# A change to a kernel

A Trainium2 kernel in raw Bass. Each change is traced through the code before it is run; then its result is given, and at the end why.

## The inputs

From the reference program:

~~~python
D_MODEL = 1024
BATCH = 1
SEQ = 256
DEPTH = 1
CHUNK = 64
EPS = 1e-6
GLA_HEADS = 4
GLA_DK = 128
GLA_DV = 128
GLA_LOWRANK = 16
GLA_TAU = 16.0
GLA_QK = GLA_HEADS * GLA_DK
GLA_V = GLA_HEADS * GLA_DV
SGU_GROUPS = 4
SGU_GROUP_DIM = 128
SGU_BLOCK = 128
SGU_W = SGU_GROUPS * SGU_GROUP_DIM
PEER_HEADS = 8
PEER_DKEY = 256
PEER_NKEYS = 128
PEER_TOPK = 16
PEER_EXPERTS = PEER_NKEYS * PEER_NKEYS
PEER_TOKEN_BLOCK = 128
IN_COLS = (GLA_QK, GLA_QK, GLA_V, GLA_V, GLA_LOWRANK, SGU_W, SGU_W, D_MODEL, D_MODEL)
IN_WIDTH = sum(IN_COLS)
GRID_W = 64
CTX_LEN = 256
RET_HEADS = 4
RET_DK = 256
RET_DV = 512
RET_CHUNK = 128
FOURIER_GROUPS = 4
FOURIER_DG = 256
D_FF = 2816
ROPE_BASE = 10000.0
N_MOD = 9
RET_QK = RET_HEADS * RET_DK
RET_V = RET_HEADS * RET_DV
FOURIER_W = FOURIER_GROUPS * FOURIER_DG
IN_COLS_2 = 2 * RET_QK + 2 * RET_V + FOURIER_W + 2 * D_MODEL
_drawn_inputs = setup_inputs
def setup_inputs(seed=0):
    out = dict(first_inputs(seed))
    for name, value in second_inputs(seed + 1).items():
        if name != "x":
            out[name + "_2"] = value
    return out
def setup_inputs(seed=0):
    import zlib
    import numpy as np
    out = dict(_drawn_inputs(seed))
    spreads = {}
    factors = {'gla_norm_g': 3.865,
     'sgu_ln_g': 6.014,
     'sgu_ln_b': 6.093,
     'sgu_b': 3.85,
     'final_g': 2.771,
     'c_ctx_2': 3.789,
     'b_ada_2': 3.154,
     'norm_ffn1_2': 8.0,
     'norm_mix_2': 8.0,
     'ret_gn_w_2': 25.823,
     'norm_ffn2_2': 31.095,
     'norm_final_2': 8.103}
    for name, (base, spread) in spreads.items():
        noise = np.random.default_rng([zlib.crc32(name.encode()), seed]).standard_normal(out[name].shape)
        drawn = base * np.exp(spread * noise) if base else spread * noise
        out[name] = __import__('jax').numpy.asarray(drawn.astype(out[name].dtype))
    for name, factor in factors.items():
        out[name] = (out[name] * factor).astype(out[name].dtype)
    return out
~~~

## The kernel

This version passes the check below. Parts that the changes do not touch are left out, as marked.

~~~python
import concourse.bass as bass
from concourse import mybir
from contextlib import ExitStack
F32 = mybir.dt.float32
F32R = mybir.dt.float32r
U32 = mybir.dt.uint32
ACT = mybir.ActivationFunctionType
ALU = mybir.AluOpType
AXX = mybir.AxisListType.X
P = 128
D = 1024
KB = D // P
T = 256
TT = T // P
EPS = 1e-6
HEADS = 4
CHUNK = 64
NCK = T // CHUNK
TAU = 16.0
PEER_HEADS, TOPK, NKEYS = 8, 16, 128
# ... lines 21 to 26 left out
N_MOD = 9
MODB = N_MOD * KB
PRE = 32
# ... lines 30 to 36 stand in the diff
    ("feat", 28),
    ("branch", 8),
    ("wout", 8),
    ("wq", 16),
    ("pre", PRE),
    ("ada", MODB),
# ... lines 43 to 51 left out
C0, _n = {}, 0
for _name, _count in ORDER:
# ... lines 54 to 59 stand in the diff
                      ("ffn2", 8), ("gn", 16), ("bada", MODB)]:
    COLS[_name] = _n
    _n += _count
NCOLS = _n
N_GLA, N_PEER, N_CTX1, N_FINAL, N_FFN1, N_MIX, N_CTXMIX, N_FFN2 = range(8)
SPLIT_NORM = {n: i for i, n in enumerate((N_GLA, N_PEER, N_CTX1, N_FFN1, N_MIX, N_CTXMIX, N_FFN2))}
# ... lines 66 to 74 stand in the diff
    def __init__(self, eng, sem, spacer=None):
        self.eng, self.sem, self.spacer, self.n, self.it, self.per = eng, sem, spacer, 0, None, 0
    def link(self, ins):
        self.n += 1
        ins.then_inc(self.sem, 1)
        self.eng.wait_ge(self.sem, at(self.n, self.per, self.it))
# ... lines 81 to 83 left out
        self.it, self.per, self.start = it, per, self.n
# ... lines 85 to 87 left out
        self.it, self.per = None, 0
# ... lines 89 to 94 left out
def build(nc, a, out):
    ctx = ExitStack()
    with ctx:
# ... lines 98 to 100 left out
        def sb(name, shape, offset=None, dt=F32):
            size = 4
            for d in shape[1:]:
                size *= d
            if offset is None:
                offset = place[0]
            place[0] = offset + (size + 31) // 32 * 32
            return nc.alloc_sbuf_tensor_at(name, shape, dt, offset=base + offset)
        RAW = sb("RAW", [P, 4, 1024], 0)
# ... lines 110 to 112 left out
        XHL = sb("XHL", [P, 2, KB, T], dt=F32R)
        XH, XL = XHL[:, 0, :, :], XHL[:, 1, :, :]
        AHP = place[0]
# ... lines 116 to 118 left out
        G = sb("G", [P, NKEYS, T])
        CL = sb("CL", [P, NCOLS])
        MOD = sb("MOD", [P, MODB, 2])
        SCG = sb("SCG", [P, 3, KB, 2])
        GH = sb("GH", [P, 2, KB, 2])
        ONES = sb("ONES", [P, P])
        IDP = sb("IDP", [P, P])
        EPSC = sb("EPSC", [P, 1])
        LGD = sb("LGD", [P, 4, 8])
        CS2 = sb("CS2", [P, KB, 2])
        CS = sb("CS", [P, KB, 32])
# ... lines 130 to 176 left out
        SEL = sb("SEL", [P, 3, TT, PEER_HEADS, TOPK])
        GSUM = sb("GSUM", [P, TT, PEER_HEADS])
        IOTA16 = sb("IOTA16", [P, TOPK], dt=U32)
# ... lines 180 to 188 stand in the diff
        XL2 = sb("XL2", [P, KB * 2 * T], dt=F32R)
        R2 = place[0]
# ... lines 191 to 243 left out
        ps = ctx.enter_context(nc.psum_tensor("ps", [P, 8, 512], F32))
# ... lines 245 to 251 left out
        landed = [s[f"raw_landed{j}"] for j in range(4)]
        hi_ready = s["hi_ready"]
# ... lines 254 to 262 stand in the diff
        U_WQ = U_WOUT + 8
        U_PRE = U_WQ + 16
        U_GATES = U_PRE + PRE
# ... lines 266 to 270 left out
        def _(sp):
            def load(slot, c, count=0):
                sp.dma_start(RAW[:, slot, :], a["wstream"][c]).then_inc(landed[slot], 16)
            sp.dma_start(H[:, :, :], a["xT"]).then_inc(s["x_landed"], 16)
            sp.dma_start(CL[:, :], a["cols"]).then_inc(s["cols_landed"], 16)
            for c in range(4):
                load(c, c)
            for dst, name in ((WA2[:, :], "wa2b"), (UM[:, :], "umat"),
                              (BONES[:, :], "bones"), (WST[:, :, :], "wsT"), (BS[:, :], "bs"),
                              (LNG[:, :], "lng"), (LNB[:, :], "lnb"),
# ... lines 281 to 296 stand in the diff
                    load((ADA_END + 4 + j) % 4, it * 4 + (ADA_END + 4 + j))
            for tt, half, ready, n in ((0, 0, "out_act", 1), (0, 1, "out_act", 2), (1, 1, "out_dve", 1), (1, 0, "out_act", 3)):
                d = slice(half * 512, half * 512 + 512)
                sp.wait_ge(s[ready], n)
                sp.dma_start(out[:, tt, d], Y1[:, tt, d]).then_inc(s["out_written"], 16)
            sp.wait_ge(s["out_written"], 64)
        @block.gpsimd
        def _(pool):
            for n, (dst, value) in enumerate(((ONES, 1.0), (EPSC, EPS), (ALR, 1.0))):
                pool.memset(dst[:, :], value).then_inc(s["pool_consts"], 1)
# ... lines 307 to 323 stand in the diff
            pool.dma_start(HX[:, :, T:2 * T], a["ctxT"]).then_inc(s["ctx_landed"], 16)
            pool.dma_start(IDENT2[:, :], a["ident"]).then_inc(s["tables_landed"], 16)
# ... lines 326 to 336 left out
            for half in range(2):
                d = slice(half * 512, half * 512 + 512)
                pool.wait_ge(s["y_gated"], half + 1)
                pool.tensor_tensor(HXT[:, 0, d], Y1[:, 0, d], HXT[:, 0, d], ALU.add).then_inc(s["y_sum0"], 1)
# ... lines 341 to 345 left out
        def _(act):
            step = Tally(act, s["act_step"])
            def split_hi(c, it=None, n=0):
                slot = c % 4
                act.wait_ge(landed[slot], at(16 * (c // 4 + 1), 4 * n, it))
                if c >= 4:
                    act.wait_ge(chunk_done, at(c - 3, n, it))
                act.activation(WH[:, slot, :], RAW[:, slot, :], ACT.Copy).then_inc(hi_ready, 1)
            def norm_square(n, k, src, tmp):
                act.activation(tmp[:, k, :], src[:, k, :], ACT.Square).then_inc(s["norm_sq"], 1)
            def norm_root(n, rms):
                act.wait_ge(s["norm_sum"], n + 1)
                act.activation(rms, ps[:, NORM_BANK[n], 0:T], ACT.Sqrt, bias=EPSC[:, 0:1],
                               scale=1.0 / D).then_inc(s["norm_rms"], 1)
# ... lines 360 to 375 left out
            act.wait_ge(s["pool_consts"], 3)
# ... lines 377 to 383 left out
            for c in range(0, 13):
                split_hi(c + 2)
                if c in (4, 8, 12):
                    n = c // 4 - 1
                    act.wait_ge(chunk_done, c + 1)
                    act.activation((KT, VT, SV)[n][:, :, :], ps[:, 4 + 2 * (n % 2):6 + 2 * (n % 2), :],
# ... lines 390 to 399 stand in the diff
                elif round_ == 2:
                    act.wait_ge(s["suffix_ready"], 1)
                    act.activation(EXS[:, :, :], ps[:, 6:8, :], ACT.Exp).then_inc(s["exs_ready"], 1)
                    act.activation(DEC[:, :, :], ps[:, 4, 0:16].rearrange("p (h c) -> p h c", h=HEADS),
                                   ACT.Exp).then_inc(s["exs_ready"], 1)
                elif round_ == 4:
                    act.wait_ge(s["o_ready"], 1)
                    o_ps = ps[:, 4:6, :].rearrange("p b (h t) -> p (b h) t", t=T)
                    act.activation(OG[:, :, :], o_ps, ACT.Copy, scale=float(P) ** -0.5).then_inc(s["og_ready"], 1)
                    act.activation(SQ2[:, :, :], o_ps, ACT.Square, scale=float(P) ** -0.5).then_inc(s["og_sq"], 1)
                elif round_ == 5:
                    act.wait_ge(s["og_sum"], 1)
                    act.activation(RMS2[:, :, :], ps[:, 6:8, :].rearrange("p b (h t) -> p (b h) t", t=T), ACT.Sqrt,
                                   bias=EPSC[:, 0:1], scale=1.0 / P).then_inc(s["og_rms"], 1)
            for n, func in enumerate((ACT.Copy, ACT.Silu, ACT.Gelu_apprx_tanh) + 4 * (ACT.Sigmoid,)):
                for j in range(4):
                    c = C0["feat"] + 4 * n + j
# ... lines 417 to 422 stand in the diff
                        act.wait_ge(s["ya_ready"], 1)
                        act.activation(MH[:, 0:4, :], OG[:, :, :], ACT.Copy).then_inc(s["y_hi"], 1)
            act.wait_ge(s["yb_ready"], 1)
            act.activation(MH[:, 4:8, :], PROJ[:, 8:12, :], ACT.Copy).then_inc(s["y_hi"], 1)
            def merged_hi(m):
                act.wait_ge(s["mg_ready"], m + 1)
                act.activation(XH[:, m, :], MG[:, m, :], ACT.Copy).then_inc(s["m_hi"], 1)
# ... lines 430 to 438 left out
            def query(c, j, it):
                act.wait_ge(chunk_done, at(c + 1, 4, it))
                act.wait_ge(s["scores_ready"], at(j + 1, 4, it))
                act.activation(QT[:, j, :], ps[:, (U_WQ + j) % 4, 0:T], ACT.Copy).then_inc(ring_evac, 1)
            def scores(i, j, it):
                act.wait_ge(s["scores_ready"], at(j + 5, 4, it) if it is not None else i + 5)
                dst = SC[:, bass.ds(it * 4 + j, 1), :, :] if it is not None else SC[:, i:i + 1, :, :]
                act.activation(dst, ps[:, 4 + j, 0:2 * P].rearrange("p (o a k) -> p o a k", o=1, a=TT),
                               ACT.Copy).then_inc(s["sc_ready"], 1)
            act.sem_inc(s["sc_ready"], 4)
# ... lines 449 to 455 left out
            for j in range(4):
                c = C0["wq"] + 12 + j
                split_hi(c + 2)
                act.wait_ge(chunk_done, c + 1)
                act.wait_ge(s["scores_ready"], 13 + j)
                act.activation(QT[:, j, :], ps[:, (U_WQ + j) % 4, 0:T], ACT.Copy).then_inc(ring_evac, 1)
                if j:
# ... lines 463 to 478 stand in the diff
                if i == 20:
                    act.wait_ge(s["vals_ready"], 1)
                    act.activation(VAL[:, :, :, :], VAL[:, :, :, :], ACT.Exp).then_inc(s["val_exp"], 1)
# ... lines 482 to 502 stand in the diff
                    act.wait_ge(chunk_done, at(PC + 2 + i - 2 + 1, 4, it))
                src = G[:, PRE_ROW + i, :] if it is None else G[:, bass.ds(it * 4 + (PRE_ROW + i), 1), :]
                dst = AH[:, i % 2, :] if it is None else AH[:, i % 2, :].unsqueeze(1)
                act.activation(dst, src, ACT.Copy).then_inc(s["a_hi"], 1)
            def expert_hi(e, it=None):
                act.wait_ge(s["gated_ready"], at(e + 1, 4, it))
                act.wait_ge(chunk_done, at(PQ + 3 + 2 * (e - 2) + 1, 8, it) if e >= 2 else PQ + e + 1)
# ... lines 510 to 516 stand in the diff
            act.wait_ge(chunk_done, PC + 1)
            act.activation(ps[:, 0, 0:T], ps[:, 0, 0:T], ACT.Gelu_apprx_tanh).then_inc(s["gelu_ready"], 1)
            split_hi(PC + 4)
            pre_hi(1)
            with act.Fori(0, PRE // 4 - 1) as it:
# ... lines 522 to 530 left out
            def up_rest(e, it=None):
                act.wait_ge(chunk_done, at(PQ + 2 * (e - 1) + 1, 8, it))
                act.activation(UT[:, e % 2, :], ps[:, e % 4, T:2 * T], ACT.Copy).then_inc(s["up_half"], 1)
            def pair(e, it=None):
# ... lines 535 to 539 left out
                else:
                    act.wait_ge(chunk_done, PC + 2)
# ... lines 542 to 571 left out
            act.activation(POUT[:, 0, :].rearrange("p (h d) -> p h d", h=2), ps[:, 4:6, :], ACT.Copy).then_inc(s["pout_act"], 1)
# ... lines 573 to 575 left out
            def ffn(n, up, down, width):
                def up_block(f, i0, it=None, ahead=True):
# ... lines 578 to 582 left out
                    act.activation(TA[:, f, 0:width], ps[:, 2 * f, 0:width],
                                   ACT.Silu).then_inc(s["ffn_silu"], 1)
                    act.wait_ge(s["ffn_prod"], at(n * FF + i0 + f + 3, 2, it))
                    dst = HIDH[:, bass.ds(it * 2 + (i0 + f), 1), 0:width] if it is not None else HIDH[:, i0 + f:i0 + f + 1, 0:width]
                    act.activation(dst, HT[:, f, 0:width].unsqueeze(1), ACT.Copy).then_inc(s["ffn_hi"], 1)
# ... lines 588 to 672 left out
            with act.Fori(0, 2) as it:
                for j in range(4):
# ... lines 675 to 677 left out
                    act.activation(XH2_8[:, bass.ds(it * 4 + j, 1), :], MG2[:, bass.ds(it * 4 + j, 1), :],
                                   ACT.Copy).then_inc(s["m2_hi"], 1)
# ... lines 680 to 685 left out
            act.activation(HXT[:, 0, :].rearrange("p (h d) -> p h d", h=2), ps[:, 4:6, :], ACT.Copy).then_inc(s["hxt_act"], 1)
# ... lines 687 to 693 left out
            def root(tt):
                act.wait_ge(s["y_squared"], 2 * tt + 2)
                act.wait_ge(s["y_bias"], tt + 1)
                act.activation(SROOT[:, tt, :], SSUM[:, tt, 1:2], ACT.Sqrt, bias=SBIAS[:, tt, :],
                               scale=1.0 / D).then_inc(s["y_root"], 1)
            def scaled(tt, half):
# ... lines 700 to 702 left out
                act.activation(Y1[:, tt, d], Y1[:, tt, d], ACT.Copy, scale=SROOT[:, tt, :]).then_inc(s["out_act"], 1)
# ... lines 704 to 713 left out
        def _(dve):
            step = Tally(dve, s["dve_step"], s["dve_spacer"])
            def split_lo(c, it=None, n=0):
                slot = c % 4
                dve.wait_ge(hi_ready, at(split_index(c) + 1, n, it))
                dve.tensor_tensor(WL[:, slot, :], RAW[:, slot, :], WH[:, slot, :].bitcast(F32),
                                  ALU.subtract).then_inc(lo_ready, 1)
# ... lines 721 to 746 left out
            for c in range(0, 13):
                split_lo(c + 2)
                if c == 0:
                    dve.wait_ge(s["pool_consts"], 4)
                    dve.wait_ge(chunk_done, 1)
                    dve.tensor_copy(ALR[0:16, :], ps[0:16, 3, 0:T]).then_inc(ring_evac, U_FEAT)
            def glu(round_, j):
# ... lines 754 to 761 left out
                elif (round_, j) == (0, 3):
# ... lines 763 to 768 stand in the diff
                    for tt in range(TT):
                        ins = dve.tensor_scalar(SV[:, tt, :], SV[:, tt, :], MV[:, tt, 0:1], MV[:, tt, 1:2],
                                                ALU.subtract, ALU.mult)
                    step.link(ins)
                elif (round_, j) == (1, 2):
                    dve.wait_ge(s["const_landed"], 16 * 11)
# ... lines 775 to 820 left out
            dve.tensor_tensor(ML[:, 0:4, :], OG[:, :, :], MH[:, 0:4, :].bitcast(F32), ALU.subtract).then_inc(s["y_lo"], 1)
            dve.wait_ge(s["yb_ready"], 1)
            dve.wait_ge(s["y_hi"], 2)
            dve.tensor_tensor(ML[:, 4:8, :], PROJ[:, 8:12, :], MH[:, 4:8, :].bitcast(F32),
                              ALU.subtract).then_inc(s["y_lo"], 1)
            gates = PROJ[:, 12:28, :].rearrange("p (b m) t -> p b m t", b=2)
            def merged_lo(m):
                dve.wait_ge(s["m_hi"], m + 1)
                dve.tensor_tensor(XL[:, m, :], MG[:, m, :], XH[:, m, :].bitcast(F32),
                                  ALU.subtract).then_inc(s["m_lo"], 1)
            for m in range(KB):
# ... lines 832 to 836 left out
                dve.tensor_tensor(MG[:, m, :], TMPM[:, 0, :], TMPM[:, 1, :], ALU.add).then_inc(s["mg_ready"], 1)
# ... lines 838 to 841 left out
            with dve.Fori(0, 2) as it:
                for j in range(4):
# ... lines 844 to 846 left out
                    dve.tensor_tensor(H[:, m, :], ps[:, (U_WOUT + j) % 4, 0:T].unsqueeze(1), H[:, m, :],
                                      ALU.add).then_inc(ring_evac, 1)
            norm(N_PEER, H, TMP8, RMS[:, :], XH, XL, lambda k: col("norm2", k))
            def top(heads):
                lists = [(u, 2 * h + side, side, tt) for u, h in enumerate(heads) for side in range(2) for tt in range(TT)]
                sums = [(u, h, tt) for u, h in enumerate(heads) for tt in range(TT)]
                dve.wait_ge(s["sc_ready"], 2 * heads[-1] + 2 + 4)
# ... lines 854 to 897 left out
            dve.wait_ge(s["iota_ready"], 1)
# ... lines 899 to 919 left out
            for sd in range(2):
                for tt in range(TT):
                    step.link(dve.tensor_tensor(EQ[:, :, :, :], IAU[:, sd, tt, :, :].unsqueeze(3).to_broadcast(big),
                                                IF[:, sd, tt, :, :].unsqueeze(2).to_broadcast(big), ALU.bitwise_xor))
                    step.link(dve.tensor_reduce(SEL[:, sd, tt, :, :], EQ[:, :, :, :], AXX, ALU.min))
            dve.wait_ge(s["val_exp"], 1)
            step.link(dve.tensor_reduce(GSUM[:, :, :], VAL[:, :, :, :], AXX, ALU.add))
            step.link(dve.reciprocal(GSUM[:, :, :], GSUM[:, :, :]))
            for tt in range(TT):
# ... lines 929 to 949 stand in the diff
                ins.then_inc(s["onehot_ready"], 1)
            def gated_rows(n):
                dve.wait_ge(s["g_ready"], n + 3)
                g = G[:, PRE_ROW:NKEYS, 8 * n:8 * n + 8]
                rows = ps[:, 2 * (n % 2):2 * (n % 2) + 2, :].rearrange("p b (t i) -> p i (b t)", t=4)
# ... lines 955 to 963 stand in the diff
            for n in range(UNITS):
# ... lines 965 to 983 stand in the diff
                q = e % 4
                dve.wait_ge(s["gelu_ready"], at(e + 1, 4, it))
                g = G[:, e:e + 1, :] if it is None else G[:, bass.ds(it * 4 + e, 1), :]
                dve.tensor_tensor(g, ps[:, q, 0:T].unsqueeze(1), g, ALU.mult).then_inc(s["gated_ready"], 1)
            def row_lo(p, row, it=None):
                g = G[:, row:row + 1, :] if it is None else G[:, bass.ds(it * 4 + row, 1), :]
                dve.wait_ge(s["a_hi"], at(p + 1, 4, it))
                dve.tensor_tensor(AL[:, p % 2:p % 2 + 1, :], g, AH[:, p % 2:p % 2 + 1, :].bitcast(F32),
                                  ALU.subtract).then_inc(s["a_lo"], 1)
# ... lines 993 to 1014 left out
            dve.wait_ge(s["g_ready"], UNITS + 2)
            expert(0)
            expert_lo(0)
            def up_sum(e, it=None):
                dve.wait_ge(s["up_half"], at(e - 1, 4, it))
                dve.tensor_tensor(ps[:, e % 4, 0:T], ps[:, e % 4, 0:T], UT[:, e % 2, :], ALU.add).then_inc(s["up_sum"], 1)
# ... lines 1021 to 1053 left out
            for b in range(4):
                hb = H[:, 2 * b:2 * b + 2, :]
                dve.tensor_tensor(hb, hb, ps[:, 4 + b, :].rearrange("p (g t) -> p g t", t=T),
                                  ALU.add).then_inc(s["peer_added"], 1)
# ... lines 1058 to 1244 left out
        def _(pe):
            def split_ready(c, it=None, n=0):
                pe.wait_ge(lo_ready, at(split_index(c) + 1, n, it))
            def bank_free(u, it=None, n=4):
                if u >= 4:
                    pe.wait_ge(ring_evac, at(u - 3, n, it))
# ... lines 1251 to 1254 left out
            def feature_chunk(c, dst, xh, xl, it=None, n=0, k0=0, start=True, stop=True, norm=None, parts=None,
                              done=True):
                split_ready(c, it, n)
                slot = c % 4
                for k in range(KB):
                    if norm is not None:
                        pe.wait_ge(s["norm_lo"], SPLIT_NORM[norm] * KB + k + 1)
                    if parts is not None:
                        pe.wait_ge(parts, k + 1)
                    w = slice(k * P, k * P + P)
                    ins = product(dst, WH[:, slot, w], WL[:, slot, w], xh[:, k0 + k, :], xl[:, k0 + k, :],
                                  start and k == 0, stop and k == KB - 1)
                if done:
                    ins.then_inc(chunk_done, 1)
            def token_chunk(c, part, bank, tiles, xh, xl, it=None, n=0):
                split_ready(c, it, n)
                slot = c % 4
# ... lines 1272 to 1295 left out
            def glu(round_):
                if round_ == 0:
                    pe.wait_ge(s["const_landed"], 16 * 11)
# ... lines 1299 to 1311 left out
                elif round_ == 3:
                    pe.wait_ge(s["kdec_ready"], 1)
                    pe.wait_ge(s["exs_ready"], 2)
                    for c in range(NCK):
                        rows = slice((c % 2) * CHUNK, (c % 2) * CHUNK + CHUNK)
# ... lines 1317 to 1334 left out
                elif round_ == 6:
                    pe.wait_ge(s["vn_ready"], 1)
                    pe.wait_ge(s["og_ready"], 1)
                    pe.wait_ge(s["pool_consts"], 4)
# ... lines 1339 to 1362 left out
            with pe.Fori(0, 2) as it:
                for j in range(4):
                    bank_free(U_WOUT + j, it)
                    feature_chunk(C0["wout"] + j, ps[:, (U_WOUT + j) % 4, 0:T], XH, XL, it, 4,
                                  parts=None if j else s["m_lo"])
            norm_sum(N_PEER, TMP8)
            def scores(j, it):
                pe.wait_ge(ring_evac, at(U_WQ + j + 1, 4, it))
                pe.wait_ge(s["sc_ready"], at(j + 1, 4, it))
# ... lines 1372 to 1376 left out
            with pe.Fori(0, 4) as it:
                for j in range(4):
                    bank_free(U_WQ + j, it)
                    feature_chunk(C0["wq"] + j, ps[:, (U_WQ + j) % 4, 0:T], XH, XL, it, 4, norm=None if j else N_PEER)
# ... lines 1381 to 1425 stand in the diff
                    ins = pe.matmul(ps[:, 2 * q + t // 4, (t % 4) * P:(t % 4) * P + P], OJ[q][:, t, :], OI[q][:, t, :],
# ... lines 1427 to 1439 stand in the diff
            def up_wide(e, c, it=None):
                split_ready(c, it, 8)
                both = ps[:, e % 4, :].rearrange("p (a t) -> p a t", a=2)
                for k in range(KB):
                    w = slice(k * P, k * P + P)
                    pe.matmul(both, WH[:, c % 4, w], XHL[:, :, k, :], start=(k == 0), stop=(k == KB - 1),
# ... lines 1446 to 1449 left out
            def down(e, p, c, it=None, n=8, first=False, last=False):
                split_ready(c, it, n)
                pe.wait_ge(s["a_lo"], at(p + 1, 4, it))
                for tt in range(TT):
                    for half in range(2):
                        t, d = slice(tt * P, tt * P + P), slice(half * 512, half * 512 + 512)
                        dst = ps[:, 4 + 2 * tt + half, :]
                        pe.matmul(dst, AH[:, e % 2, t], WH[:, c % 4, d], start=first, stop=False)
                        pe.matmul(dst, AL[:, e % 2, t], WH[:, c % 4, d], start=False, stop=False)
# ... lines 1459 to 1466 stand in the diff
            down(0, 0, PC + 2, first=True)
            with pe.Fori(0, PRE // 4 - 1) as it:
                for i in range(1, 5):
                    down(i, i, PC + 2 + i, it, 4)
            for i in range(PRE - 3, PRE):
# ... lines 1472 to 1521 left out
            def hidden(c, k, it=None, first=False, last=False):
                split_ready(c, it, 4)
                kk = slice(k, k + 1) if it is None else bass.ds(it * 4 + k, 1)
# ... lines 1525 to 1638 left out
            with pe.Fori(0, 2) as it:
                for j in range(4):
                    bank_free(U_WOUT2 + j, it)
                    feature_chunk(C0["wout2"] + j, ps[:, (U_WOUT2 + j) % 4, 0:T], XH2_8, XL2_8, it, 4,
                                  parts=None if j else s["m2_lo"])
# ... lines 1644 to 1669 left out
def lay_out(x):
# ... lines 1671 to 1674 left out
    def tokens(w):
        return w.reshape(4, 2, P, 512).transpose(0, 2, 1, 3).reshape(4, P, 1024)
# ... lines 1677 to 1679 left out
    q, k, v, r, alr, su, sv, ga, gb = np.split(w, [512, 1024, 1536, 2048, 2064, 2576, 3088, 4112], axis=1)
    parts = [features(np.concatenate([alr, np.zeros((D, P - 16), alr.dtype)], axis=1))]
    parts += [tokens(k), tokens(v), tokens(sv)]
    parts += [features(np.concatenate([q, r, su, ga, gb], axis=1))]
    parts += [features(np.concatenate([x["w_branch_a"][0], x["w_branch_b"][0]], axis=0)), features(x["w_out"][0])]
# ... lines 1685 to 1692 stand in the diff
            order.append(up[e + 2:e + 3])
        order.append(down[e:e + 1])
    parts += order
# ... lines 1696 to 1714 left out
    one = np.float64(1)
# ... lines 1716 to 1720 left out
    row, column = (np.arange(T) // 64).astype(np.float32), (np.arange(T) % 64).astype(np.float32)
# ... lines 1722 to 1726 left out
    same = sidx[:, None] // CHUNK == sidx[None, :] // CHUNK
# ... lines 1728 to 1766 left out
~~~

## The check

Each version is built for the chip and then run in the instruction-level simulator with its race detector on. The run must end, and the outputs must be finite and agree with the reference within bounds. A version can fail by a data race, a semaphore race, a deadlock, NaN or inf, wrong values, a read of memory that it has not written, or a refusal by the build. The simulator fills memory that was never written with NaN and refuses most reads of bytes that still belong to an earlier tile. The race detector takes semaphore waits and drains, with what follows from them, as order. Queue order serves between TensorE's matmuls and transposes, except in the row-tile case below; on another engine it does not order a compute instruction's write after an earlier compute instruction's read, whatever the distance. It also counts as data races, when nothing orders them, two engines on one PSUM bank and 32-partition quadrant, reads included; two matmuls from different row tiles of one tiling mode into one bank and quadrant; and two Pool instructions in which different Q7 cores both read or both write the same 16 partitions, the cores being counted from each operand's start partition. A wait on an engine's compute instruction covers its earlier compute instructions. Most reads of SBUF or PSUM bytes last written under another tensor's name are refused, padding included.

## Change 1, to the kernel above

~~~diff
--- before.py
+++ after.py
@@ -30,7 +30,8 @@
 PRE_ROW = NKEYS - PRE
 NE = NKEYS - PRE
 UNITS = T // 8
-ADA_UNITS = UNITS - 2
+EARLY = 12
+OWN = 6
 ORDER = [
     ("alr", 1),
     ("tok", 12),
@@ -54,6 +55,19 @@
     C0[_name] = _n
     _n += _count
 NCH = _n
+AFTER = range(3, 3 + 2 * EARLY, 2)
+C_PRE, C_ADA = [], []
+_n = C0["pre"]
+for _i in range(PRE):
+    C_PRE.append(_n)
+    _n += 1
+    if _i in AFTER:
+        C_ADA.append(_n)
+        _n += 1
+C_ADA += range(_n, C0["peer"])
+assert len(C_ADA) == MODB
+def last_pre(slot):
+    return max(c for c in C_PRE if c % 4 == slot)
 COLS = {}
 _n = 0
 for _name, _count in [("norm1", 8), ("norm2", 8), ("final", 8), ("gla", 4), ("ffn1", 8), ("mix", 8),
@@ -66,9 +80,11 @@
 NORM_BANK = (4, 4, 3, 4, 4, 0, 4, 0)
 CTX_E = NE - 10
 def ada_through(n):
-    return min(MODB, (n + 1) * MODB // ADA_UNITS)
-def turn_after(done):
-    return done // 4 - 1 if done >= 6 and done % 4 == 2 else None
+    return min(MODB, EARLY + 2 * (n + 1))
+GROUPS = MODB // 4
+EARLY_GROUPS = EARLY // 4
+TURN_UNIT = [max(2 * g - (EARLY_GROUPS + 1), g) for g in range(GROUPS)]
+assert len(set(TURN_UNIT)) == GROUPS and TURN_UNIT[-1] < UNITS - 1
 def at(first, step, it):
     return first if it is None else it * step + first
 class Tally:
@@ -180,9 +196,9 @@
         assert place[0] <= REG + PRE_ROW * 1024
         OJ = [sb("OJ0", [P, 8, P], 16384 + 3 * 4096), sb("OJ1", [P, 8, P], 16384)]
         OI = [sb("OI0", [P, 8, P], 32768 + 3 * 4096), sb("OI1", [P, 8, P], 32768)]
-        MROW = sb("MROW", [P, 2, 512], 32768 + 2 * 4096)
-        SLT = sb("SLT", [P, 3, T], AHP)
+        MROW = sb("MROW", [P, 2, 256], 32768 + 2 * 4096)
         IOTA = sb("IOTA", [P, P])
+        SLT = sb("SLT", [P, 4, T], AHP)
         assert place[0] <= REG
         HX = sb("HX", [P, KB, 2 * T], 57344)
         XH2 = sb("XH2", [P, KB * 2 * T], REG, dt=F32R)
@@ -254,9 +270,11 @@
         lo_ready = s["lo_ready"]
         chunk_done = s["chunk_done"]
         ring_evac = s["ring_evac"]
-        ADA, ADA_END = C0["ada"], C0["ada"] + MODB
+        ADA_END = C0["peer"]
         def split_index(c):
-            return c if c < ADA else c - MODB
+            return c - sum(a < c for a in C_ADA)
+        def early_row(g):
+            return G[:, PRE_ROW - 16 + 2 * g:PRE_ROW - 14 + 2 * g, P:2 * P]
         U_ALR, U_FEAT = 3, 4
         U_BRANCH = U_FEAT + 28
         U_WOUT = U_BRANCH + 8
@@ -281,16 +299,17 @@
                               (K12T[:, :, :], "k12T"), (CS2[:, :, :], "cT"), (LGD[:, 0, :], "decays"),
                               (IDP[:, :], "ident")):
                 sp.dma_start(dst, a[name]).then_inc(s["const_landed"], 16)
-            with sp.Fori(0, ADA // 4) as it:
+            looped = C0["pre"] // 4
+            with sp.Fori(0, looped) as it:
                 for j in range(4):
                     sp.wait_ge(lo_ready, at(j + 1, 4, it))
                     load(j, it * 4 + (j + 4))
-            sp.wait_ge(lo_ready, ADA)
-            load(0, ADA + 3)
-            with sp.Fori(0, MODB // 4) as it:
-                for j in range(4):
-                    sp.wait_ge(chunk_done, at(ADA + 1 + j, 4, it))
-                    load((ADA + 4 + j) % 4, it * 4 + (ADA + 4 + j))
+            for c in range(4 * looped, ADA_END):
+                if c in C_ADA:
+                    sp.wait_ge(chunk_done, c + 1)
+                else:
+                    sp.wait_ge(lo_ready, split_index(c) + 1)
+                load(c % 4, c + 4)
             with sp.Fori(0, (NCH - ADA_END - 4) // 4) as it:
                 for j in range(4):
                     sp.wait_ge(lo_ready, at(ADA_END + 4 + j - 3 - MODB, 4, it))
@@ -307,17 +326,26 @@
                 pool.wait_ge(s["pool_consts"], n + 1)
             pool.wait_ge(s["const_landed"], 16 * 11)
             pool.memset(WST[64:128, :, 0:64], 0.0).then_inc(s["pool_consts"], 1)
+            pool.wait_ge(s["pool_consts"], 4)
+            pool.memset(CS[:, :, :], 0.0).then_inc(s["cs_zeroed"], 1)
+            pool.wait_ge(s["cs_zeroed"], 1)
             pool.wait_ge(ring_evac, U_WOUT)
             pool.iota(IOTA16[:, :], [[NKEYS, TOPK]], 0, 0, allow_small_or_imprecise_dtypes=True).then_inc(s["iota_ready"], 1)
             pool.wait_ge(s["iota_ready"], 1)
-            pool.iota(IOTA[:, :], [[1, P]], 0, 0, allow_small_or_imprecise_dtypes=True).then_inc(s["iota_ready"], 1)
-            pool.wait_ge(s["pool_consts"], 4)
-            pool.memset(CS[:, :, :], 0.0).then_inc(s["cs_zeroed"], 1)
-            pool.wait_ge(lo_ready, C0["wq"] + 2)
-            for c in range(C0["wq"] + 2, ADA):
-                pool.wait_ge(hi_ready, c + 1)
+            def pool_lo(c):
+                pool.wait_ge(hi_ready, split_index(c) + 1)
                 pool.tensor_tensor(WL[:, c % 4, :], RAW[:, c % 4, :], WH[:, c % 4, :].bitcast(F32),
                                    ALU.subtract).then_inc(lo_ready, 1)
+            pool.wait_ge(lo_ready, C0["wq"] + 2)
+            for c in [*range(C0["wq"] + 2, C0["pre"]), *C_PRE]:
+                pool_lo(c)
+            pool.wait_ge(chunk_done, last_pre(2) + 1)
+            pool.iota(IOTA[:, :], [[1, P]], 0, 0, allow_small_or_imprecise_dtypes=True).then_inc(s["iota_ready"], 1)
+            pool_lo(C0["peer"])
+            pool.wait_ge(s["row_turned"], GROUPS)
+            pool.wait_ge(s["onehot_ready"], UNITS)
+            pool.wait_ge(s["act_hots"], UNITS)
+            pool_lo(C0["peer"] + 1)
             pool.wait_ge(chunk_done, C0["peer"] + PRE + 3 + 2 * 63 + 1)
             pool.dma_start(CTX[:, :, :], a["ctxT"]).then_inc(s["ctx_early"], 16)
             pool.wait_ge(chunk_done, C0["up1"])
@@ -390,10 +418,14 @@
                                    (ACT.Copy, ACT.Copy, ACT.Gelu_apprx_tanh)[n]).then_inc(s["tok_ready"], 1)
             def glu(round_):
                 if round_ == 0:
+                    act.wait_ge(s["const_landed"], 16 * 11)
                     act.wait_ge(s["z_ready"], 1)
+                    act.activation(LGD[:, 1, :], LGD[:, 0, :], ACT.Abs)
                     step.link(act.activation(LG1[:, :, :], ps[:, 4:6, :], ACT.Abs))
+                    act.activation(LGD[:, 1, :], LGD[:, 1, :], ACT.Exp, scale=-1.0)
                     step.link(act.activation(LG1[:, :, :], LG1[:, :, :], ACT.Exp, scale=-1.0))
                     act.activation(LG1[:, :, :], LG1[:, :, :], ACT.Ln, bias=ONES[:, 0:1]).then_inc(s["ln_ready"], 1)
+                    act.activation(LGD[:, 2, :], LGD[:, 1, :], ACT.Ln, bias=ONES[:, 0:1]).then_inc(s["lgd_ready"], 1)
                 elif round_ == 1:
                     act.wait_ge(s["sgu_var"], 1)
                     act.activation(MV[:, :, 1:2], MV[:, :, 1:2], ACT.Sqrt, bias=EPSC[:, 0:1]).then_inc(s["sgu_std"], 1)
@@ -417,6 +449,9 @@
                     split_hi(c + 2)
                     act.wait_ge(chunk_done, c + 1)
                     act.activation(PROJ[:, 4 * n + j, :], ps[:, (U_FEAT + j) % 4, 0:T], func).then_inc(ring_evac, 1)
+                    if (n, j) == (1, 0):
+                        act.wait_ge(s["cs_zeroed"], 1)
+                        act.activation(CS[:, :, 0:2], CS2[:, :, :], ACT.Silu).then_inc(s["cs_ready"], 1)
                     if j == 0:
                         glu(n)
                     if n == 6 and j == 2:
@@ -463,16 +498,10 @@
                     scores(11 + j, j - 1, None)
             split_hi(C0["pre"] + 2)
             scores(15, 3, None)
-            act.wait_ge(s["const_landed"], 16 * 11)
-            act.wait_ge(s["cs_zeroed"], 1)
-            act.activation(CS[:, :, 0:2], CS2[:, :, :], ACT.Silu).then_inc(s["cs_ready"], 1)
-            step.link(act.activation(LGD[:, 1, :], LGD[:, 0, :], ACT.Abs))
-            step.link(act.activation(LGD[:, 1, :], LGD[:, 1, :], ACT.Exp, scale=-1.0))
-            act.activation(LGD[:, 2, :], LGD[:, 1, :], ACT.Ln, bias=ONES[:, 0:1]).then_inc(s["lgd_ready"], 1)
             for i in range(PRE):
-                c = C0["pre"] + i
-                if i and c + 2 < ADA:
-                    split_hi(c + 2)
+                c = C_PRE[i]
+                if i and i + 2 < PRE:
+                    split_hi(C_PRE[i + 2])
                 act.wait_ge(chunk_done, c + 1)
                 act.activation(G[:, PRE_ROW + i, :], ps[:, (U_PRE + i) % 4, 0:T],
                                ACT.Gelu_apprx_tanh).then_inc(ring_evac, 1)
@@ -482,21 +511,48 @@
                 if i == PRE - 5:
                     act.wait_ge(s["slots_turned"], 1)
                     act.activation(SLT[:, 0:2, :], ps[:, 4, :].rearrange("p (a t) -> p a t", t=T), ACT.Copy)
-                    act.activation(SLT[:, 2, :], ps[:, 5, 0:T], ACT.Copy).then_inc(s["slots_ready"], 1)
+                    act.activation(SLT[:, 2, :], ps[:, 5, 0:T], ACT.Copy)
+                    act.activation(SLT[:, 3, :], ps[:, 5, 0:T], ACT.Copy, scale=-1.0).then_inc(s["slots_ready"], 1)
+                for g in range(EARLY_GROUPS):
+                    if i == AFTER[4 * g + 3] + 1:
+                        act.wait_ge(chunk_done, C_ADA[4 * g + 3] + 1)
+                        act.activation(early_row(g), ps[:, 6 + g % 2, 0:256].rearrange("p (i j) -> p i j", i=2),
+                                       ACT.Copy).then_inc(s["mrow_ready"], 1)
+            def hots(n):
+                q = n % 2
+                if n < 2:
+                    act.wait_ge(chunk_done, last_pre((3, 0)[n]) + 1)
+                else:
+                    act.wait_ge(s["onehot_used"], n + 1)
+                for t in range(OWN, 8):
+                    own = slice(8 * n + t, 8 * n + t + 1)
+                    ins = act.activation(OI[q][:, t, :], IOTA[:, :], ACT.Abs, bias=SLT[:, 0, own], scale=-1.0)
+                step.link(ins)
+                for t in range(OWN, 8):
+                    own = slice(8 * n + t, 8 * n + t + 1)
+                    ins = act.activation(OI[q][:, t, :], OI[q][:, t, :], ACT.Relu, bias=SLT[:, 2, own],
+                                         scale=SLT[:, 3, own])
+                ins.then_inc(s["act_hots"], 1)
+            PC = C0["peer"]
             act.sem_inc(s["g_ready"], 2)
-            done = 0
+            act.wait_ge(s["iota_ready"], 2)
+            act.wait_ge(s["slots_ready"], 1)
+            hots(0)
             for n in range(UNITS):
+                if n + 1 < UNITS:
+                    hots(n + 1)
                 act.wait_ge(s["onehot_used"], n + 3)
                 act.activation(G[:, 0:PRE_ROW, 8 * n:8 * n + 8],
                                ps[:, 2 * (n % 2):2 * (n % 2) + 2, :].rearrange("p b (t i) -> p i (b t)", t=4)[:, 0:PRE_ROW, :],
                                ACT.Copy).then_inc(s["g_ready"], 1)
-                while done < MODB // 4 and ada_through(n) >= 4 * done + 4:
-                    act.wait_ge(chunk_done, ADA + 4 * done + 4)
-                    if done >= 2:
-                        act.wait_ge(s["row_turned"], done - 1)
-                    act.activation(MROW[:, done % 2, :], ps[:, 6 + done % 2, :], ACT.Copy).then_inc(s["mrow_ready"], 1)
-                    done += 1
-            PC = C0["peer"]
+                for g in range(EARLY_GROUPS, GROUPS):
+                    if ada_through(n - 1) < 4 * g + 4 == ada_through(n):
+                        act.wait_ge(chunk_done, C_ADA[4 * g + 3] + 1)
+                        if g >= EARLY_GROUPS + 2:
+                            act.wait_ge(s["row_turned"], g - 1)
+                        act.activation(MROW[:, g % 2, :], ps[:, 6 + g % 2, 0:256], ACT.Copy).then_inc(s["mrow_ready"], 1)
+                if n == UNITS - 2:
+                    split_hi(PC)
             PQ = PC + PRE
             def pre_hi(i, it=None):
                 if it is not None or i >= 2:
@@ -510,7 +566,7 @@
                 src = G[:, e, :] if it is None else G[:, bass.ds(it * 4 + e, 1), :]
                 dst = AH[:, e % 2, :] if it is None else AH[:, e % 2, :].unsqueeze(1)
                 act.activation(dst, src, ACT.Copy).then_inc(s["a_hi"], 1)
-            for c in range(4):
+            for c in range(1, 4):
                 split_hi(PC + c)
             act.wait_ge(s["gm_ready"], UNITS + 2)
             pre_hi(0)
@@ -763,6 +819,9 @@
                     dve.wait_ge(s["ln_ready"], 1)
                     dve.scalar_tensor_tensor(LOGA[:, :, :], ps[:, 4:6, :], 0.0, LG1[:, :, :], ALU.min,
                                              ALU.subtract).then_inc(s["loga_ready"], 1)
+                    dve.wait_ge(s["lgd_ready"], 1)
+                    dve.scalar_tensor_tensor(LGD[:, 3, :], LGD[:, 0, :], 0.0, LGD[:, 2, :], ALU.min,
+                                             ALU.subtract).then_inc(s["lgd_done"], 1)
                 elif (round_, j) == (1, 1):
                     dve.wait_ge(s["sgu_std"], 1)
                     step.link(dve.reciprocal(MV[:, :, 1:2], MV[:, :, 1:2]))
@@ -929,21 +988,18 @@
                 ins = dve.tensor_tensor(SEL[:, 2, tt, :, :], VAL[:, tt, :, :],
                                         GSUM[:, tt, :].unsqueeze(2).to_broadcast(full), ALU.mult)
             ins.then_inc(s["sel_ready"], 1)
-            dve.wait_ge(s["lgd_ready"], 1)
-            dve.scalar_tensor_tensor(LGD[:, 3, :], LGD[:, 0, :], 0.0, LGD[:, 2, :], ALU.min,
-                                     ALU.subtract).then_inc(s["lgd_done"], 1)
             dve.wait_ge(s["slots_ready"], 1)
             dve.wait_ge(s["iota_ready"], 2)
             wide = [P, 8, P]
             def onehots(n):
                 q, tok = n % 2, slice(8 * n, 8 * n + 8)
                 if n < 2:
-                    dve.wait_ge(chunk_done, ADA - 1 + n)
+                    dve.wait_ge(chunk_done, last_pre((3, 0)[n]) + 1)
                 else:
                     dve.wait_ge(s["onehot_used"], n + 1)
                 dve.tensor_tensor(OJ[q][:, :, :], IOTA[:, :].unsqueeze(1).to_broadcast(wide),
                                   SLT[:, 1, tok].unsqueeze(2).to_broadcast(wide), ALU.is_equal)
-                for t in range(8):
+                for t in range(OWN):
                     own = slice(8 * n + t, 8 * n + t + 1)
                     ins = dve.tensor_scalar(OI[q][:, t, :], IOTA[:, :], SLT[:, 0, own], SLT[:, 2, own],
                                             ALU.is_equal, ALU.mult)
@@ -955,9 +1011,12 @@
                 dve.tensor_tensor(g, rows[:, PRE_ROW:NKEYS, :], g, ALU.mult).then_inc(s["gm_ready"], 1)
             def row_sum(g):
                 dve.wait_ge(s["row_turned"], g + 1)
-                turned = ps[:, 5, :].rearrange("p (i r c) -> p i r c", i=4, r=4)
-                dve.tensor_reduce(MOD[:, 4 * g:4 * g + 4, :], turned[:, :, :, 0:2].rearrange("p i r c -> p i c r"),
-                                  AXX, ALU.add).then_inc(s["row_summed"], 1)
+                turned = ps[:, 5, 0:256].rearrange("p (i r c) -> p i r c", i=2, r=4)
+                for half in range(2):
+                    ins = dve.tensor_reduce(MOD[:, 4 * g + 2 * half:4 * g + 2 * half + 2, :],
+                                            turned[:, :, 2 * half:2 * half + 2, 0:2].rearrange("p i r c -> p i c r"),
+                                            AXX, ALU.add)
+                ins.then_inc(s["row_summed"], 1)
             dve.sem_inc(s["gm_ready"], 2)
             onehots(0)
             dve.wait_ge(ring_evac, U_GATES)
@@ -965,19 +1024,15 @@
                 if n + 1 < UNITS:
                     onehots(n + 1)
                 gated_rows(n)
-                if n >= 1:
-                    for done in range(ada_through(n - 2) + 1 if n >= 2 else 1, ada_through(n - 1) + 1):
-                        if turn_after(done) is not None:
-                            row_sum(turn_after(done))
+                if n >= 1 and n - 1 in TURN_UNIT:
+                    row_sum(TURN_UNIT.index(n - 1))
             PC = C0["peer"]
-            dve.wait_ge(lo_ready, ADA)
-            split_lo(PC)
-            row_sum(MODB // 4 - 1)
-            dve.wait_ge(s["row_summed"], MODB // 4)
+            dve.wait_ge(s["row_summed"], GROUPS)
             bada = CL[:, COLS["bada"]:COLS["bada"] + MODB].unsqueeze(2).to_broadcast([P, MODB, 2])
             step.link(dve.tensor_tensor(MOD[:, :, :], MOD[:, :, :], bada, ALU.add))
             dve.sem_inc(s["mod_ready"], 1)
-            for c in range(1, 4):
+            dve.wait_ge(lo_ready, split_index(PC + 1) + 1)
+            for c in range(2, 4):
                 split_lo(PC + c)
             PQ = PC + PRE
             def expert(e, it=None):
@@ -1381,45 +1436,49 @@
                     if j:
                         scores(j - 1, it)
                 scores(3, it)
-            def pre_up(i, it=None):
-                bank_free(U_PRE + i, it)
-                feature_chunk(C0["pre"] + i, ps[:, (U_PRE + i) % 4, 0:T], XH, XL, it, 4)
-            with pe.Fori(0, PRE // 4 - 1) as it:
-                for i in range(4):
-                    pre_up(i, it)
-            pe.wait_ge(s["sc_ready"], 16 + 4)
-            pe.wait_ge(s["sel_ready"], 1)
-            for n in range(3):
-                for tt in range(TT):
-                    ins = pe.transpose(ps[:, 4 + n // 2, (n % 2) * T + tt * P:(n % 2) * T + tt * P + P],
-                                       SEL[:, n, tt, :, :].rearrange("p h k -> p (h k)"), IDP[:, :])
-            ins.then_inc(s["slots_turned"], 1)
-            for i in range(PRE - 4, PRE):
-                pre_up(i)
             def mod_chunk(i):
-                c, bank = ADA + i, 6 + (i // 4) % 2
+                c, bank = C_ADA[i], 6 + (i // 4) % 2
                 pe.wait_ge(landed[c % 4], 16 * (c // 4 + 1))
-                for kk in range(2):
-                    k = 2 * (i % 4) + kk
-                    rows = slice(32 * (k % 4), 32 * (k % 4) + 32)
-                    ins = pe.matmul(ps[rows, bank, :], CS[:, k, :], RAW[:, c % 4, kk * 512:kk * 512 + 512],
-                                    start=(k < 4), stop=(k >= 4))
+                if i >= 8 and i % 4 == 0:
+                    pe.wait_ge(s["mrow_ready"], i // 4 - 1)
+                for group in range(4):
+                    half, kk = divmod(group, 2)
+                    rows, w0 = slice(32 * group, 32 * group + 32), kk * 512 + half * 256
+                    ins = pe.matmul(ps[rows, bank, 0:256], CS[:, 2 * (i % 4) + kk, :], RAW[:, c % 4, w0:w0 + 256],
+                                    start=(i % 4 == 0), stop=(i % 4 == 3))
                 ins.then_inc(chunk_done, 1)
             def turn_row(g):
                 pe.wait_ge(s["mrow_ready"], g + 1)
                 if g:
                     pe.wait_ge(s["row_summed"], g)
-                for i in range(4):
-                    ins = pe.transpose(ps[:, 5, i * P:i * P + P], MROW[:, g % 2, i * P:i * P + P], IDP[:, :])
+                for i in range(2):
+                    row = MROW[:, g % 2, i * P:i * P + P] if g >= EARLY_GROUPS else early_row(g)[:, i, :]
+                    ins = pe.transpose(ps[:, 5, i * P:i * P + P], row, IDP[:, :])
                 ins.then_inc(s["row_turned"], 1)
             pe.wait_ge(s["cs_ready"], 1)
             pe.wait_ge(s["const_landed"], 16 * 11)
+            done = 0
+            for i in range(PRE):
+                if i == AFTER[0]:
+                    pe.wait_ge(s["sc_ready"], 16 + 4)
+                if i == PRE - 4:
+                    pe.wait_ge(s["sel_ready"], 1)
+                    for n in range(3):
+                        for tt in range(TT):
+                            ins = pe.transpose(ps[:, 4 + n // 2, (n % 2) * T + tt * P:(n % 2) * T + tt * P + P],
+                                               SEL[:, n, tt, :, :].rearrange("p h k -> p (h k)"), IDP[:, :])
+                    ins.then_inc(s["slots_turned"], 1)
+                bank_free(U_PRE + i)
+                feature_chunk(C_PRE[i], ps[:, (U_PRE + i) % 4, 0:T], XH, XL)
+                if i in AFTER:
+                    mod_chunk(done)
+                    done += 1
             pe.wait_ge(ring_evac, U_GATES)
             pe.sem_inc(s["onehot_used"], 2)
-            done = 0
             for n in range(UNITS):
                 q = n % 2
                 pe.wait_ge(s["onehot_ready"], n + 1)
+                pe.wait_ge(s["act_hots"], n + 1)
                 pe.wait_ge(s["g_ready"], n + 1)
                 pe.wait_ge(s["gm_ready"], n + 1)
                 for t in range(8):
@@ -1427,13 +1486,10 @@
                                     start=True, stop=True)
                 ins.then_inc(s["onehot_used"], 1)
                 while done < ada_through(n):
-                    if done >= 8 and done % 4 == 0:
-                        pe.wait_ge(s["mrow_ready"], done // 4 - 1)
                     mod_chunk(done)
                     done += 1
-                    if turn_after(done) is not None:
-                        turn_row(turn_after(done))
-            turn_row(MODB // 4 - 1)
+                if n in TURN_UNIT:
+                    turn_row(TURN_UNIT.index(n))
             PC = C0["peer"]
             def up(e, c, it=None):
                 feature_chunk(c, ps[:, e % 4, 0:T], XH, XL, it, 8)
@@ -1459,8 +1515,8 @@
                         ins = pe.matmul(dst, AH[:, e % 2, t], WL[:, c % 4, d], start=False, stop=last)
                 ins.then_inc(chunk_done, 1)
             PQ = PC + PRE
-            pe.wait_ge(s["g_ready"], UNITS + 2)
-            pe.wait_ge(s["gm_ready"], UNITS + 2)
+            pe.wait_ge(s["g_ready"], UNITS + 1)
+            pe.wait_ge(s["gm_ready"], UNITS + 1)
             up(0, PC)
             up(1, PC + 1)
             pe.wait_ge(s["mod_ready"], 1)
@@ -1685,8 +1741,11 @@
     parts += [features(x["peer_wq"][0])]
     up = features(x["peer_u"][0].T)
     down = x["peer_v"][0].reshape(P, P, D)
-    parts += [up[PRE_ROW:NKEYS]]
-    parts += [tokens(x["w_ada_2"][0][:, n:n + 512]) for n in range(0, N_MOD * D, 512)]
+    ada = np.concatenate([tokens(x["w_ada_2"][0][:, n:n + 512]) for n in range(0, N_MOD * D, 512)], axis=0)
+    both = np.empty((PRE + MODB, P, 1024), up.dtype)
+    both[[c - C0["pre"] for c in C_PRE]] = up[PRE_ROW:NKEYS]
+    both[[c - C0["pre"] for c in C_ADA]] = ada
+    parts += [both]
     order = [up[0:1], up[1:2], down[PRE_ROW:NKEYS]]
     for e in range(NE):
         if e + 2 < NE:
~~~

### Trace

1. Hunks in order.
- Constants: `EARLY = 12`, `OWN = 6`.
- Stream tables: `AFTER`, `C_PRE`, `C_ADA`, `last_pre`, `GROUPS`, `TURN_UNIT`, new `ada_through`.
- SBUF: MROW halves, IOTA moves behind MROW, SLT gains a fourth row.
- Helpers: `split_index` and `early_row` (rows of G).
- SP: unrolled loads with mixed `lo_ready`/`chunk_done` waits.
- Pool: earlier CS memset, later IOTA, `pool_lo` for pre chunks, PC and PC+1.
- ACT: LGD chain in round 0, CS Silu at (1,0), pre loop, SLT row 3, early rows, `hots`, MROW, early `split_hi(PC)`.
- DVE: LGD step, six OI columns, two reduces per `row_sum`, split_lo only for PC+2 and PC+3.
- PE: new `mod_chunk` on banks 6/7, `turn_row` on bank 5, interleave, weaker final waits.
- `lay_out`: interleaved chunks.

2. Chunk numbers. Starts: pre 73, ada 105, peer 177. AFTER is 3,5,...,25. C_PRE begins 73..76, C_ADA begins 77, then 78, 79, ada 80. C_PRE[25]=109, ada 110, C_PRE[26..31]=111..116, and the remaining 60 ada chunks are 117..176. The total is 72, so the assert holds. `lay_out` uses the same lists. `split_index` gives 73+i for C_PRE[i] and 105 for PC, matching the `hi_ready` and `lo_ready` order.

3. Can SP overwrite RAW early or stall? `looped` is 18, covering c=0..71 and loading 4..75. Then c=72 waits `lo_ready` 73 and loads 76. c=77 waits `chunk_done` 78 and loads 81. c=176 loads 180. The next loop starts at `lo_ready` 106, which is PC's low half. At i=4 ACT's split of 81 needs chunk 77, which PE runs after pre 3 behind `sc_ready` 20; ACT issues scores(15) before its pre loop. Generally C_PRE[i+2]-4 precedes C_PRE[i], so there is no cycle.

4. Placement. WH and WL slots are 4096 bytes, as the OJ/OI offsets suggest, with WL at 32768. MROW is 40960..43008 and IOTA 43008..43520, both in slot 2; OI0 is slot 3 and OI1 slot 0. `last_pre` of 2, 3, 0 is 114, 115, 116. Pool's iota waits `chunk_done` 115, so the last slot-2 reader is over. ACT's first MROW write follows `chunk_done` 117. PC uses slot 1, which nothing aliases. PC+1 uses slot 2, and Pool first waits `row_turned` 18, `onehot_ready` 32 and `act_hots` 32, covering every MROW and IOTA reader.

5. DVE then writes slots 3 and 0 for PC+2 and PC+3. Slot 3's last reader is unit 30, and slot 0's is unit 31. `gated_rows(31)` needs `g_ready` 34, which ACT gives after `onehot_used` 34, so both are finished. ACT's WH splits for PC+2 and PC+3 follow the same wait. DVE waits `lo_ready` 107 before adding to it, so Pool's and DVE's increments are ordered.

6. `hots`. For n≥2 the wait is `onehot_used` n+1, reached after unit n-2, the previous reader of that buffer. The Abs is linked before the Relu. The formula Relu(w - w·|d|) gives w at d=0 and 0 elsewhere for w≥0; w is an exponential over its sum. Bias and scale are [P,1] SBUF operands, legal on ScalarE. SLT row 3 precedes `slots_ready`. SLT under AH: `pre_hi(0)` follows PE's use through `act_hots` and `onehot_used` 34.

7. `mod_chunk`. Group 0..3 writes quadrant 32*group, columns half*256, contraction block 2*(i%4)+kk. `tokens` stores kk then 512 columns, so w0=kk*512+half*256 is right. Each quadrant starts only at i%4=0. The Trainium skill's PSUM page says `first_mm` clears bits per bank and quadrant, so four open groups in four quadrants do not disturb one another. After transposing, r=2*half+kk and block i gives column half*256+i*128, which is MOD index 4g+2*half+i; `row_sum` writes exactly that.

8. Bank reuse. Index 8 waits `mrow_ready` 1, index 12 (unit 0) waits 2, index 16 (unit 2) waits 3. Early rows are copied at i=10, 18, 26, after the fourth chunk of each group. Banks 6/7 are first written behind `sc_ready` 20, so the scores have left. Slot transposes use banks 4/5. `turn_row(0)` overwrites bank 5 after `act_hots` 1, later than ACT's SLT reads there.

9. Does the turn schedule lock? TURN_UNIT is 0,1,2,3,4,6,8,...,30. At unit 1, turn 1 waits `row_summed` 1; DVE n=1 needs `g_ready` 4, and ACT n=1 needs `onehot_used` 4, incremented before the turn. At unit 4, turn 4 waits `mrow_ready` 5 from ACT n=3 and `row_summed` 4 from DVE n=4; DVE needs `g_ready` 7, for which unit 4's matmuls are done. ACT's MROW for g=5 at n=5 waits `row_turned` 4, made in unit 3. Turn 17 is at unit 30, summed at DVE n=31. No circle appears.

10. `split_hi(PC)` at n=30 waits `chunk_done` 174; chunk 173 is index 68, done in unit 28. Pool can then give 106. PE's final waits of 33 cover unit 30, whose banks 0 and 1 `up(0)` and `up(1)` use. Banks 2 and 3 wait longer: the next instruction is `down`, whose `a_lo` follows ACT's `gm_ready` 34. Banks 4..7 follow `mod_ready`.

11. CS and LGD. Pool waits for its memset, and ACT waits `cs_zeroed`. CS2 and LGD have landed because glu(0) waits 11 transfers and eleven are listed. Each in-place LGD stage sits before a link on a later LG1 instruction, and a wait covers earlier ones. DVE waits `lgd_ready`.

12. Early rows occupy G rows 80..85, columns 128..255, from i=10 until unit 2. Could ACT's G copies overwrite them? Unit n writes columns 8n..8n+7, so only n≥16 does, and that is ordered behind the turns. Could a top-k tensor lie on those rows? The printed assert bounds them by row 96 only, and the placements are left out, so this stays open. The creation of `s`, which must supply `act_hots`, and whatever else lies in AHP's last 512 bytes are also left out.

13. Weighing: no printed line yields a fault. The riskiest new access is the WL slot 2 overlay, closed by `pool.wait_ge(s["row_turned"], GROUPS)` and the two waits after it; the unseen neighbours of the early rows hold the remaining doubt. The forecast is a pass.

Verdict before the run: it passes the check (chance of passing: 80 in 100).

### Result

The version passed the check. It also gave the right result on a Trainium2 chip.

## Why change 1 passed

A near version failed with a data race:

~~~text
RaceCondition: Serialization hazard (Pool instruction with Q7 core 0 writing SBUF partitions 64-79 then Pool instruction with Q7 core 4 writing SBUF partitions 64-79): the earlier instruction is Pool instruction #8 and engine Pool is only synchronized with Pool instructions through #7 when the current instruction issues; two Q7 cores both reading, or both writing, the same 16 SBUF partitions at the same time can corrupt data and hang the Pool engine (seen on trn2 hardware). Make the Pool engine wait for the earlier instruction's completion before it issues the current one.
Earlier instruction:
[cut]
~~~

From that version to this one:

~~~diff
--- before.py
+++ after.py
@@ -327,7 +327,10 @@
             pool.wait_ge(s["const_landed"], 16 * 11)
             pool.memset(WST[64:128, :, 0:64], 0.0).then_inc(s["pool_consts"], 1)
+            pool.wait_ge(s["pool_consts"], 4)
             pool.memset(CS[:, :, :], 0.0).then_inc(s["cs_zeroed"], 1)
+            pool.wait_ge(s["cs_zeroed"], 1)
             pool.wait_ge(ring_evac, U_WOUT)
             pool.iota(IOTA16[:, :], [[NKEYS, TOPK]], 0, 0, allow_small_or_imprecise_dtypes=True).then_inc(s["iota_ready"], 1)
+            pool.wait_ge(s["iota_ready"], 1)
             def pool_lo(c):
                 pool.wait_ge(hi_ready, split_index(c) + 1)
@@ -544,5 +547,5 @@
                                ACT.Copy).then_inc(s["g_ready"], 1)
                 for g in range(EARLY_GROUPS, GROUPS):
-                    if 4 * g + 4 == ada_through(n):
+                    if ada_through(n - 1) < 4 * g + 4 == ada_through(n):
                         act.wait_ge(chunk_done, C_ADA[4 * g + 3] + 1)
                         if g >= EARLY_GROUPS + 2:
~~~

The easiest place to break is the start of the Pool queue. The change moves `pool.memset(CS[:, :, :], 0.0)` to directly behind `pool.memset(WST[64:128, :, 0:64], 0.0)`.

The WST operand starts at partition 64, so Q7 core 0 writes partitions 64-79. The CS operand starts at 0, so core 4 writes them. Queue order does not order those cores. The rule comes from the message, with the stated check; the GPSIMD page also says that consecutive Pool instructions are no barrier between cores.

The near version lacked `pool.wait_ge(s["pool_consts"], 4)` between the two memsets. Its message names core 0, then core 4, on 64-79, with Pool synchronized only through #7. The WST memset is the printed Pool write that starts at partition 64. It makes the fourth `pool_consts` increment, and the wait orders exactly that.

In the kernel before the change, the same wait stood before the CS memset. The first iota followed the WST memset through `pool.wait_ge(ring_evac, U_WOUT)`, since DVE increments `ring_evac` behind its own `pool_consts` 4 wait.

The waits on `cs_zeroed` and `iota_ready` sit between operands that both start at partition 0. Whether either is needed is not run.

The trace in hindsight. The forecast was right, but the trace never compared Q7 cores: step 11 says only "Pool waits for its memset", so the near version's hazard stays unexamined and the pass rests on other checks. Steps 3, 4, 8 and 9 close slot reuse, bank reuse and the turn schedule, and their numbers recount correctly. Step 6 is false in "follows PE's use": the printed readers of SLT are `hots` on ACT and `onehots` on DVE, while PE reads OI and OJ; `pre_hi(0)` stands behind `gm_ready` 34. Step 12 rested on left-out placements and semaphore creation. The pass shows that the build accepts `act_hots`, and that the simulator found no conflict on the early rows or on the 512 extra bytes.

To carry over. When a change moves a Pool instruction next to another, compare the start partitions of their operands: if different Q7 cores then write the same 16 partitions, look for a wait on the first one's completion.
